# A change to a kernel

A Trainium2 kernel in Tile for eight cores. Each change is traced through the code before it is run; then its result is given, and at the end why.

## The inputs

From the reference program:

~~~python
D_MODEL = 2048
BATCH = 1
SEQ = 256
DEPTH = 1
GRID_W = 64
CTX_LEN = 256
RET_HEADS = 8
RET_DK = 128
RET_DV = 128
RET_CHUNK = 128
RET_W = RET_HEADS * RET_DV
MLA_HEADS = 8
MLA_Q_LORA = 512
MLA_KV_LORA = 256
MLA_NOPE = 128
MLA_ROPE = 64
MLA_DV = 128
MLA_W = MLA_HEADS * MLA_DV
Q_BLOCK = 128
MIX_W = RET_W + MLA_W
IN_SIZES = (RET_HEADS * RET_DK, RET_HEADS * RET_DK, RET_W, RET_W, MLA_Q_LORA, MLA_KV_LORA, MLA_ROPE)
IN_W = sum(IN_SIZES)
N_GROUPS = 4
EXPERTS_PER_GROUP = 8
TOP_K = 2
D_EXPERT = 512
ROPE_BASE = 10000.0
EPS = 1e-6
DEEPNORM_ALPHA = (2.0 * DEPTH) ** 0.25
DEEPNORM_BETA = (8.0 * DEPTH) ** -0.25
F32 = jnp.float32
kernel_name = 'hybrid_retention_mla_hmoe_diffusion_block'
~~~

The reference program's inputs, by name, type and shape, before any split over the cores:

~~~text
x: bfloat16 [1, 256, 2048]
c: bfloat16 [1, 2048]
ctx: bfloat16 [1, 256, 2048]
c_ctx: bfloat16 [2048]
w_ada: bfloat16 [1, 2048, 12288]
b_ada: bfloat16 [1, 12288]
w_in: bfloat16 [1, 2048, 4928]
ret_decay: bfloat16 [1, 2, 8]
ret_gn_w: bfloat16 [1, 1024]
mla_q_norm: bfloat16 [1, 512]
mla_kv_norm: bfloat16 [1, 256]
w_uq: bfloat16 [1, 512, 1536]
w_ukv: bfloat16 [1, 256, 2048]
w_o: bfloat16 [1, 2048, 2048]
ln1_w: bfloat16 [1, 2048]
ln1_b: bfloat16 [1, 2048]
router_group_w: bfloat16 [1, 2048, 4]
router_group_b: bfloat16 [1, 4]
router_expert_w: bfloat16 [1, 4, 2048, 8]
router_expert_b: bfloat16 [1, 4, 8]
expert_w_gate: bfloat16 [1, 4, 8, 2048, 512]
expert_w_up: bfloat16 [1, 4, 8, 2048, 512]
expert_w_down: bfloat16 [1, 4, 8, 512, 2048]
ln2_w: bfloat16 [1, 2048]
ln2_b: bfloat16 [1, 2048]
~~~

## The kernel

This version passes the check below. Parts that the changes do not touch are left out, as marked.

~~~python
import numpy as np
from concourse import mybir
from contextlib import ExitStack
import concourse.bass as bass
from concourse.kernels.custom_comms.mesh import (
    tile_mesh_allgather_device as allgather, tile_mesh_alltoall_device as alltoall)
G = [list(range(8))]
ALL = ("core_a", "core_b", "hbm")
BF, F16, F32 = mybir.dt.bfloat16, mybir.dt.float16, mybir.dt.float32
AF = mybir.ActivationFunctionType
OP = mybir.AluOpType
EPS = 1e-6
ALPHA = 2.0 ** 0.25
D = 2048
C = 64
RING = 20
RING2 = 6
FETCH = (5, 1, 6, 3, 48)
def input_shard_spec():
    ex = (None, ("core_a", "core_b"), "hbm", None, None)
    return {
        "expert_w_gate": ex, "expert_w_up": ex, "expert_w_down": ex,
        "w_uq": (None, None, ALL), "w_ukv": (None, None, ALL),
        "ret_decay": (None, None, ALL), "ret_gn_w": (None, ALL),
    }
# ... lines 26 to 28 left out
    def table(width):
        half = width // 2
        fr = 10000.0 ** (-np.arange(0, half, 2, dtype=np.float32) / half)
        cs, sn = [], []
        for p in (rows, cols):
            a = p[:, None].astype(np.float32) * fr[None].astype(np.float32)
            cs += [np.cos(a)]
            sn += [np.sin(a)]
        return np.concatenate(cs, 1), np.concatenate(sn, 1)
# ... lines 38 to 41 left out
def kernel(tc, ins, outs):
    nc = tc.nc
    V, A, P, T, S = nc.vector, nc.scalar, nc.gpsimd, nc.tensor, nc.sync
# ... lines 45 to 66 left out
    with ExitStack() as top:
# ... lines 68 to 74 left out
        def ps(dt=F32):
            return psp.tile([128, 512 if dt == F32 else 1024], dt, name="ps", tag="ps")
        def warm(n):
            for _ in range(n):
                w_ = ps()
                T.matmul(out=w_[:], lhsT=id16, rhs=k16[:, 0:512], start=True, stop=True)
        bulk = []
        def load(o, i, ahead=3, after=None):
            ins_ = S.dma_start(out=o, in_=i)
            if len(bulk) >= ahead:
                tc.add_manual_dep(ins_.ins, bulk[-ahead].ins.name, mybir.DependencyInfo(
                    mybir.DependencyClass.Sync, mybir.DependencyReason.DATA), reason="pace")
            if after is not None:
                tc.add_manual_dep(ins_.ins, after.ins.name, mybir.DependencyInfo(
                    mybir.DependencyClass.Sync, mybir.DependencyReason.DATA), reason="behind the exchange")
            bulk.append(ins_)
            return ins_
        def load_ada(pool, part):
            ts = []
            for hf in range(2):
                t = (pool.tile([128, 8, 256], BF, name="ada%d%d" % (part, hf), offset=4096 * (1 + 2 * part + hf)) if pool is pa
                     else wtile([128, 8, 256]))
                src = ins["w_ada"][0, :, bass.ds(pid * 256 + 2048 * part, 256)].rearrange("(p k) c -> p k c", p=128)
                load(t[:], src[:, 8 * hf:8 * hf + 8, :])
                ts.append(t)
            return ts
        xc = pa.tile([64, 2048], BF, name="xc", offset=0)
        cc = sb.tile([128, 2, 16], BF, name="cc")
        k16 = sb.tile([128, 512], F16, name="k16")
        sel = sb.tile([32, 15, 128], F16, name="csel")
        ropec = p1.tile([128, 2, 192], F32, name="ropec")
        brow = sb.tile([6, 256], BF, name="brow")
# ... lines 107 to 115 left out
        wlx = pa.tile([128, 16, 104], BF, name="wlx", offset=45056)
        load(wlx[:], i=ins["w_in"][0, :, bass.ds(pid * 104 + 4096, 104)].rearrange("(k p) c -> p k c", p=128))
        wlc = pa.tile([128, 16, 40], BF, name="wlc", offset=48384)
        load(wlc[:], ins["w_in"][0, :, bass.ds(pid * 40 + 4608, 40)].rearrange("(k p) c -> p k c", p=128))
        wuq = p1.tile([128, 4, 192], BF, name="wuq")
        load(wuq[:], ins["w_uq"][0].rearrange("(p k) c -> p k c", p=128))
        wukv = p1.tile([128, 2, 256], BF, name="wukv")
# ... lines 123 to 126 left out
        mhalf = sb.tile([128, 8], F32, name="mhalf")
        P.memset(mhalf[:], -0.5)
        dec = p1.tile([128, 2], BF, name="dec")
        P.dma_start(out=dec[:], in_=ins["ret_decay"].rearrange("a b c -> a (b c)").broadcast_to([128, 2]))
        nrm = p1.tile([128, 6], BF, name="nrm")
# ... lines 132 to 135 left out
        one16 = sb.tile([128, 128], F16, name="one16")
        P.memset(one16[:], 1.0)
        dmat = p1.tile([128, 512], F32, name="dmat")
        P.iota(dmat[:].rearrange("p (a b) -> p a b", a=2), pattern=[[-128, 2], [1, 256]], base=0, channel_multiplier=-1,
               allow_small_or_imprecise_dtypes=True)
        def rstd(o, var_eps, n):
            P.tensor_tensor(out=o, in0=var_eps, in1=mhalf[:o.shape[0], 0:n], op=OP.pow)
        KS = 128.0 ** -0.5
        dd, dm = [], []
        for sgn in (0, 1):
            a_ = p1.tile([128, 512], F32, name="dd%d" % sgn, tag="pe%d" % sgn)
            b_ = p1.tile([128, 512], F32, name="dm%d" % sgn)
            V.tensor_scalar(out=a_[:], in0=dmat[:], scalar1=0.0, scalar2=None, op0=OP.max if sgn == 0 else OP.min)
            V.tensor_scalar(out=b_[:], in0=dmat[:], scalar1=0.0, scalar2=KS, op0=OP.is_ge if sgn == 0 else OP.is_le, op1=OP.mult)
            dd.append(a_)
            dm.append(b_)
        lg = p1.tile([128, 6], F32, name="lg")
# ... lines 153 to 155 left out
        sc = pa.tile([128, 2, 16], F32, name="sc", offset=26784)
        sth = pa.tile([128, 2, 16], F32, name="sth", offset=26912)
        sh = sb.tile([128, 16, 2, 2], F16, name="sh")
        A.activation(out=sth[:], in_=cc[:], func=AF.Tanh, scale=0.5)
        st6 = pa.tile([64, 4, 6], F32, name="st6", offset=26624)
        for j in range(4):
            V.bn_stats(out=st6[:, j, :], in_=xc[:, 512 * j:512 * j + 512])
        mv = pa.tile([64, 4], F32, name="mv", offset=26752)
# ... lines 164 to 166 left out
        xn = pa.tile([64, 2048], F16, name="xn", offset=20480)
        xto = pa.tile([128, 16, 64], F16, name="xto", offset=24576)
        pt = ps(F16)
        for hf in range(2):
# ... lines 171 to 176 left out
            if hf:
                pin = V.tensor_copy(o_, pt[:, 512:1024])
            else:
                A.copy(out=o_, in_=pt[:, 0:512])
        xtg = pa.tile([128, 8, 16, 64], F16, name="xtg", offset=28672)
# ... lines 182 to 188 left out
        nlg = p1.tile([128, 4], F32, name="nlg")
        V.tensor_scalar(out=nlg[:, 0:1], in0=lg[:, 1:2], scalar1=-1.0, scalar2=None, op0=OP.mult)
        V.tensor_scalar(out=nlg[:, 2:4], in0=lg[:, 0:2], scalar1=256.0, scalar2=None, op0=OP.mult)
        dk = p1.tile([128, 4, 256], F32, name="dk")
# ... lines 193 to 195 left out
        dtmp = p1.tile([128, 512], F32, name="dtmp")
        A.activation(out=dkc, in_=dmat[:], func=AF.Exp, scale=lg[:, 0:1], bias=nlg[:, 2:3])
        A.activation(out=dtmp[:], in_=dmat[:], func=AF.Exp, scale=nlg[:, 0:1], bias=nlg[:, 3:4])
        id32 = sb.tile([128, 128], F32, name="id32")
        blk32 = sb.tile([128, 128], F32, name="blk32")
# ... lines 201 to 203 left out
        for h in range(2):
            T.matmul(out=pb_[:, 6 * h:6 * h + 6], lhsT=brow[:, 128 * h:128 * h + 128], rhs=id16[:6, :6], start=True, stop=True)
        bcol = sb.tile([128, 6, 2], F32, name="bcol")
        V.tensor_copy(bcol[:].rearrange("p j h -> p h j"), pb_[:, 0:12].rearrange("p (h j) -> p h j", h=2))
        def ada_mm(dst, ts, h, n):
            for k in range(16):
                T.matmul(out=dst, lhsT=ts[k // 8][:, k % 8, 128 * h:128 * h + 128],
                         rhs=sh[:, k, :, 0:n], start=k == 0, stop=k == 15)
        mo = pa.tile([128, 2, 2, 2], F32, name="mo", offset=27040)
# ... lines 213 to 222 left out
        modg = pa.tile([128, 8, 2, 2, 2], F32, name="modg", offset=50944)
# ... lines 224 to 234 left out
        xa = sb.tile([128, 512], F32, name="xa")
        A.activation(out=xa[:], in_=px[:], func=AF.Copy, scale=ALPHA)
        win = pa.tile([128, 16, 512], BF, name="win", offset=53248)
        def load_win(hf, after):
            for j in range(4):
                load(after=after, o=win[:, 8 * hf:8 * hf + 8, 128 * j:128 * j + 128],
                     i=ins["w_in"][0, 1024 * hf:1024 * hf + 1024, bass.ds(pid * 128 + 1024 * j, 128)].rearrange(
                         "(k p) c -> p k c", p=128))
        load_win(0, mo_in)
        xm = pa.tile([128, 16, 2, 256], F16, name="xm", offset=69632)
        eng = "VAVVAVPVVAVVAVPVVAVVAVPVVAVVAVPV"
        for k in range(16):
            for s in range(2):
# ... lines 248 to 251 left out
                if e_ == "A":
                    A.activation(out=o_, in_=i_, func=AF.Identity, bias=shf, scale=scl)
                else:
                    (V if e_ == "V" else P).tensor_scalar(out=o_, in0=i_, scalar1=scl, scalar2=shf, op0=OP.mult, op1=OP.add)
        rope = p1.tile([128, 2, 384], F32, name="rope")
        for th in range(2):
# ... lines 258 to 267 left out
        lat = pa.tile([128, 288], F16, name="lat", offset=49664)
# ... lines 269 to 277 left out
        lx = p1.tile([128, 2, 832], F16, name="lx", tag="lx")
        lc = p1.tile([128, 2, 320], F16, name="lc")
        cnk = p1.tile([128, 2048], F32, name="cnk", tag="t8a")
        cn = cnk[:, 0:1024].rearrange("p (a b) -> p a b", a=2)
        kn = cnk[:, 1024:2048].rearrange("p (a b) -> p a b", a=4)
        ckt = p1.tile([128, 2, 2048], F16, name="ckt", tag="t8b")
        cnt = ckt[:, :, 0:1024].rearrange("p l (a b) -> p l a b", a=4)
        knt = ckt[:, :, 1024:2048].rearrange("p l (a b) -> p l a b", a=2)
        qp = p1.tile([128, 2, 64], F32, name="qp")
        kp = p1.tile([128, 2, 64], F32, name="kp")
# ... lines 288 to 294 left out
        def do_rope(dst, src, th, n, nh, c0, s0):
            w = 4 * nh
            ct = rope[:, th, c0:c0 + w].unsqueeze(1).broadcast_to([128, n, w])
            t1 = p1.tile([128, 256], F32, name="rp1")
            t2 = p1.tile([128, 256], F32, name="rp2")
# ... lines 300 to 308 left out
        nrmf = p1.tile([128, 6], F32, name="nrmf")
# ... lines 310 to 318 left out
        def main_x(hf, th):
            for k in range(8 * hf, 8 * hf + 8):
                T.matmul(out=qkvg[th][:], lhsT=xm[:, k, 0, 128 * th:128 * th + 128], rhs=win[:, k, :],
                         start=k == 0, stop=k == 15)
        def main_c(hf, th):
            for k in range(8 * hf, 8 * hf + 8):
                T.matmul(out=kvc[th][:, 0:256], lhsT=xm[:, k, 1, 128 * th:128 * th + 128],
                         rhs=win[:, k, 128:384], start=k == 0, stop=k == 15)
# ... lines 327 to 330 left out
        def do_rope(dst, src, ct, st, n, w):
            t1 = p1.tile([128, 256], F32, name="rp1")
            t2 = p1.tile([128, 256], F32, name="rp2")
            t1v = t1[:, 0:n * w].rearrange("p (n w) -> p n w", n=n)
            t2v = t2[:, 0:n * w].rearrange("p (n w) -> p n w", n=n)
            V.tensor_tensor(out=t1v, in0=src, in1=ct, op=OP.mult)
            f = w // 4
            for a in range(2):
                v = [x.rearrange("p n (h a f) -> p n h a f", h=2, a=2) for x in (t2v, src, st)]
                for i in range(n) if n * 2 > 4 else [slice(0, n)]:
                    V.tensor_tensor(out=v[0][:, i, :, a, :], in0=v[1][:, i, :, 1 - a, :], in1=v[2][:, i, :, a, :], op=OP.mult)
            V.tensor_tensor(out=dst, in0=t1v, in1=t2v, op=OP.add)
        ss = p1.tile([128, 6], F32, name="ss")
        junk = p1.tile([128, 512], F32, name="junk", tag="pe1")
        junk2 = p1.tile([128, 512], F32, name="junk2", tag="pe0")
# ... lines 346 to 354 left out
        rs = p1.tile([128, 6], F32, name="rs")
        rstd(rs[:, 0:2], ss[:, 0:2], 2)
        kpc = p1.tile([128, 2, 64], F32, name="kpc")
# ... lines 358 to 361 left out
        for i in (0, 1, 4, 5, 2, 3):
            s_, n = srcs[i]
            if i in (0, 1, 4):
                V.tensor_scalar(out=cn[:, i] if i < 2 else kn[:, i - 2], in0=s_, scalar1=rs[:, i:i + 1], scalar2=None, op0=OP.mult)
            else:
                A.activation(out=kn[:, i - 2], in_=s_, func=AF.Copy, scale=rs[:, i:i + 1])
        pha.close()
        ring = phr.enter_context(tc.sbuf_pool(name="ring", bufs=1, reuse_waits="tile"))
        slot = [0]
        order = list(range(RING)) + list(range(8)) + [RING + i for i in range(RING2)]
        order += list(range(8, RING)) + (list(range(RING + RING2)) * 8)
        def wtile(shape):
            o = order[slot[0]]
            pool, o = (ring, o) if o < RING else (rings[0], o - RING)
            t = pool.tile(shape, BF, name="ew%d" % slot[0], offset=4096 * o)
            slot[0] += 1
            return t
        rings = []
        ada25 = [load_ada(ring, j) for j in (2, 3, 4)]
        wo = p1.tile([128, 2, 2048], BF, name="wo")
# ... lines 382 to 384 left out
        gnw = p1.tile([128, 128], BF, name="gnw")
        S.dma_start(out=gnw[:], in_=ins["ret_gn_w"].broadcast_to([128, 128]))
        lrow = p1.tile([4, 4, 512], BF, name="lrow")
        for i, nm in enumerate(("ln1_w", "ln1_b", "ln2_w", "ln2_b")):
            S.dma_start(out=lrow[:, i, :], in_=ins[nm][0].rearrange("(q c) -> q c", q=4))
        rb = sb.tile([32, 36], BF, name="rb")
        S.dma_start(out=rb[:, 0:4], in_=ins["router_group_b"][0:1, :].broadcast_to([32, 4]))
        S.dma_start(out=rb[:, 4:36], in_=ins["router_expert_b"].rearrange("o g e -> o (g e)").broadcast_to([32, 32]))
        rwg = sb.tile([128, 4, 4, 4], BF, name="rwg")
        rwe = sb.tile([128, 4, 4, 4, 8], BF, name="rwe")
# ... lines 395 to 398 left out
        def weights():
            for kind, e in (("gu", 0), ("gu", 1), ("d", 0), ("gu", 2), ("d", 1), ("d", 2), ("gu", 3), ("d", 3)):
                for gu, nm in enumerate(("expert_w_gate", "expert_w_up") if kind == "gu" else ()):
                    for c4 in range(4):
                        w = wtile([128, 4, 512])
                        load(w[:], ins[nm][0, 0, e, 512 * c4:512 * c4 + 512].rearrange("(k p) f -> p k f", p=128))
                        chunks[e, gu, c4] = w
                        yield
                for c4 in range(4 if kind == "d" else 0):
                    if e > 1:
                        w = wtile([128, 4, 512])
                        load(w[:], ins["expert_w_down"][0, 0, e, :, 512 * c4:512 * c4 + 512].rearrange("(k p) f -> p k f", p=128))
                    else:
                        w = wtile([128, 2048])
                        load(w[:], ins["expert_w_down"][0, 0, e, 128 * c4:128 * c4 + 128])
# ... lines 414 to 416 left out
        def fetch(n, after=None):
            i = len(bulk)
            for _, _ in zip(range(n), stream):
                pass
            if after is not None:
                tc.add_manual_dep(bulk[i].ins, after.ins.name, mybir.DependencyInfo(
                    mybir.DependencyClass.Sync, mybir.DependencyReason.DATA), reason="behind the exchange")
        fetch(FETCH[0])
        def mod_cols(j, ts):
            p_ = ps()
            for h in range(2):
                ada_mm(p_[:, 2 * h:2 * h + 2].unsqueeze(2), ts, h, 1)
            c_ = sb.tile([128, 2], F32, name="mc%d" % j)
            pv_ = p_[:, 0:4].rearrange("p (h l) -> p h l", h=2)
            V.tensor_tensor(out=c_[:], in0=pv_[:, :, 0], in1=bcol[:, j], op=OP.add)
            if j == 4:
                V.scalar_tensor_tensor(out=c_[:], in0=c_[:], scalar=1.0, in1=pv_[:, :, 1], op0=OP.add, op1=OP.add)
            else:
                V.tensor_tensor(out=c_[:], in0=c_[:], in1=pv_[:, :, 1], op=OP.add)
            return c_
        mrg = p1.tile([8, 4, 256], F32, name="mrg")
        def mod_rows(cols, name):
            n = len(cols)
            mrow = p1.tile([1, 1024], F32, name=name, tag="t8a")
            for i2 in range(0, n, 2):
                p_ = ps()
                for i in range(i2, min(n, i2 + 2)):
                    for h in range(2):
                        o0 = 256 * (i - i2) + 128 * h
                        T.transpose(out=p_[0:1, o0:o0 + 128], in_=cols[i][:, h:h + 1], identity=id32[:])
                w_ = 256 * min(2, n - i2)
                A.copy(out=mrow[:, 256 * i2:256 * i2 + w_], in_=p_[0:1, 0:w_])
            return mrow
        def spread(row, name):
            hl = p1.tile([8, 2, 256], F16, name="hl" + name)
            P.tensor_copy(hl[:, 0], row)
            P.tensor_tensor(out=hl[:, 1], in0=row, in1=hl[:, 0], op=OP.subtract)
            p_ = ps()
            for b in range(2):
                for l in range(2):
                    T.matmul(out=p_[:, 256 * b:256 * b + 256], lhsT=sel[0:8, 5 + b], rhs=hl[:, l], start=l == 0, stop=l == 1)
            t = sb.tile([128, 512], F32, name=name)
            A.copy(out=t[:], in_=p_[:])
            return t[:]
        def spread_ln(i):
            pw_ = ps()
            T.matmul(out=pw_[:], lhsT=sel[0:4, 4], rhs=lrow[:, i], start=True, stop=True)
            t = sb.tile([128, 512], BF, name="lnw%d" % i)
            A.copy(out=t[:], in_=pw_[:])
            lnw.append(t)
        lnw = []
        def split(dst, src, w):
            A.activation(out=dst[:, 0], in_=src, func=AF.Copy, scale=w)
            V.scalar_tensor_tensor(out=dst[:, 1], in0=src, scalar=w, in1=dst[:, 0], op0=OP.mult, op1=OP.subtract)
# ... lines 471 to 479 left out
        kpt = p1.tile([64, 512], F32, name="kpt")
# ... lines 481 to 498 left out
        qn = p1.tile([128, 256], F32, name="qn")
# ... lines 500 to 504 left out
        kno = p1.tile([128, 512], F32, name="kno")
# ... lines 506 to 512 left out
        qpt = p1.tile([64, 256], F32, name="qpt")
# ... lines 514 to 516 left out
        qk = p1.tile([128, 2, 2, 128], F16, name="qk")
        kc = p1.tile([128, 2, 128], F16, name="kc")
        vv = p1.tile([128, 4, 128], F16, name="vv")
        sg = p1.tile([128, 2, 128], F32, name="sg")
        tg = p1.tile([128, 2, 128], F32, name="tg")
        def rope_main(th):
            A.copy(out=vv[:, 2 + th, :], in_=qkvg[th][:, 256:384])
            A.activation(out=tg[:, th], in_=qkvg[th][:, 384:512], func=AF.Tanh, scale=0.5)
            do_rope(qk[:, th], qkvg[th][:, 0:256].rearrange("p (n w) -> p n w", n=2),
                    rope[:, th, 0:128].unsqueeze(1).broadcast_to([128, 2, 128]),
                    rope[:, th, 128:256].unsqueeze(1).broadcast_to([128, 2, 128]), 2, 128)
        rope_main(0)
        pp = p1.tile([128, 2, 512], F16, name="pp")
        SCL = 192.0 ** -0.5
        psc = [ps(), ps()]
        mxs, pes = [], []
        def scores(th):
            T.matmul(out=psc[th][:], lhsT=qn[:, 128 * th:128 * th + 128], rhs=kno[:], start=True, stop=False)
            T.matmul(out=psc[th][:], lhsT=qpt[:, 128 * th:128 * th + 128], rhs=kpt[:], start=False, stop=True)
            mx = p1.tile([128, 8], F32, name="mx", tag="mx%d" % th)
            V.tensor_reduce(out=mx[:, 0:1], in_=psc[th][:], axis=mybir.AxisListType.X, op=OP.max)
            V.tensor_scalar(out=mx[:, 1:2], in0=mx[:, 0:1], scalar1=-SCL, scalar2=None, op0=OP.mult)
            pe_ = p1.tile([128, 512], F32, name="pe_", tag="pe%d" % th)
            A.activation(out=pe_[:], in_=psc[th][:], func=AF.Exp, scale=SCL, bias=mx[:, 1:2], accum_out=mx[:, 2:3])
            mxs.append(mx)
            pes.append(pe_)
# ... lines 543 to 559 left out
        qkt = p1.tile([128, 768], F16, name="qkt")
        A.copy(out=qkt[:], in_=pq[:, 0:768])
        vm = p1.tile([128, 4, 128], F16, name="vm")
# ... lines 563 to 569 left out
        pt_s = p1.tile([128, 4, 256], F16, name="pt_s")
# ... lines 571 to 574 left out
        at = p1.tile([128, 4, 256], F16, name="at")
        for j2 in range(2):
            pa_ = ps()
            for j in range(2):
                T.matmul(out=pa_[:, 256 * j:256 * j + 256], lhsT=qkt[:, 256 + 128 * (2 * j2 + j):384 + 128 * (2 * j2 + j)],
                         rhs=qkt[:, 0:256], start=True, stop=True)
            V.tensor_tensor(out=at[:, 2 * j2:2 * j2 + 2].rearrange("p a b -> p (a b)"), in0=pa_[:],
                            in1=dk[:, 2 * j2:2 * j2 + 2].rearrange("p a b -> p (a b)"), op=OP.mult)
# ... lines 583 to 591 left out
        mixT = p1.tile([128, 2, 256], F16, name="mixT")
# ... lines 593 to 596 left out
        ret = p1.tile([128, 2, 128], F16, name="ret")
        m2 = p1.tile([128, 2, 4], F32, name="m2")
        on = p1.tile([128, 2, 128], F32, name="on")
        for th in range(2):
            s6 = p1.tile([128, 6], F32, name="s6", tag="s6%d" % th)
# ... lines 602 to 605 left out
        for th in range(2):
            V.scalar_tensor_tensor(out=on[:, th], in0=po[:, 128 * th:128 * th + 128], scalar=m2[:, th, 0:1], in1=sg[:, th],
                                   op0=OP.subtract, op1=OP.mult)
        for th in range(2):
            V.tensor_scalar(out=ret[:, th], in0=on[:, th], scalar1=m2[:, th, 3:4], scalar2=None, op0=OP.mult)
        mcols += [mod_cols(4, ada25[2]), mod_cols(5, ada25[3])]
        pr = ps(F16)
        for th in range(2):
            T.transpose(out=pr[:, 128 * th:128 * th + 128], in_=ret[:, th], identity=id16)
        V.tensor_copy(mixT[:, 0], pr[:, 0:256])
        mrow = mod_rows(mcols, "mrow")
        part = p1.tile([128, 4, 2, 512], F16, name="part")
        recv = p1.tile([128, 4, 2, 512], F16, name="recv", tag="t8b")
        g2b = sb.tile([128, 4, 512], F16, name="g2b")
        g2h = sb.tile([8, 256], F16, name="g2h")
        def spread_gate2(q):
            pg2 = ps()
            for b in range(2):
                T.matmul(out=pg2[:, 256 * b:256 * b + 256], lhsT=sel[0:8, 7 + 2 * q + b], rhs=g2h[:], start=True, stop=True)
            A.copy(out=g2b[:, q], in_=pg2[:])
        with tc.collective(replica_groups=G, shared_outs=[mrg[:], recv[:]], sems=5, stream="wo") as cc_:
            i1 = cc_.remote_dma_broadcast_einops(mrg[:].rearrange("r j c -> r (j c)"), mrow[:],
                                                 remote_sem=cc_.sems[0], repeat="R p f -> S (R p) f")
            i2 = []
            for n in range(4):
                for th in range(2):
                    pw = ps()
                    for j in range(2):
                        T.matmul(out=pw[:], lhsT=mixT[:, j, 128 * th:128 * th + 128], rhs=wo[:, j, 512 * n:512 * n + 512],
                                 start=j == 0, stop=j == 1)
                    if th % 2:
                        pin = A.copy(out=part[:, n, th], in_=pw[:])
                    else:
                        V.tensor_copy(part[:, n, th], pw[:])
                i2.append(cc_.remote_dma_broadcast_einops(recv[:, n], part[:, n], remote_sem=cc_.sems[1 + n],
                                                          rearrange="R (S tl) th c -> S (R tl) th c", sizes={"tl": 16}))
                if n == 0:
                    fetch(FETCH[1], pin)
            cc_.wait_inc(cc_.sems[0], i1, acquire=[mrg[:]])
            gate1 = spread(mrg[:, 0], "gate1")
            spread_ln(0)
            for i in range(1, 4):
                spread_ln(i)
            shift2, scale2 = spread(mrg[:, 1], "shift2"), spread(mrg[:, 2], "scale2")
            P.tensor_copy(g2h[:], mrg[:, 3])
            mix = ps()
            for n in range(4):
                cc_.wait_inc(cc_.sems[1 + n], i2[n], acquire=[recv[:, n]])
                for th in range(2):
                    T.matmul(out=mix[32 * n:32 * n + 32, :], lhsT=sumk[:, 32 * th:32 * th + 32], rhs=recv[:, n, th],
                             start=th == 0, stop=th == 1, skip_group_check=True, tile_position=(0, 32 * n))
        phb.close()
        p2 = ph2.enter_context(tc.sbuf_pool(name="p2", bufs=1, side=right, reuse_waits="tile"))
        rings.append(ph2.enter_context(tc.sbuf_pool(name="ring2", bufs=1, side=right, reuse_waits="tile")))
        fetch(FETCH[2], pin)
        rwf = p2.tile([128, 4, 4, 36], F32, name="rwf")
        V.tensor_copy(rwf[:, :, :, 0:4], rwg[:])
        for g in range(4):
            V.tensor_copy(rwf[:, :, :, 4 + 8 * g:12 + 8 * g], rwe[:, g])
        ida = p2.tile([128, 128], F32, name="ida")
        V.tensor_scalar(out=ida[:], in0=id32[:], scalar1=ALPHA, scalar2=None, op0=OP.mult)
        epsc = p2.tile([128, 1], F32, name="epsc")
        P.memset(epsc[:], EPS)
        def norm_stats(u, pieces=1, before=None):
            s6 = p2.tile([128, 2, 6], F32, name="ls6", tag="ls6")
            m = p2.tile([128, 8], F32, name="lm", tag="lm")
            w = 512 // pieces
            for i in range(pieces):
                if before:
                    before(i)
                V.bn_stats(out=s6[:, i], in_=u[:, w * i:w * i + w])
            V.bn_aggr(out=m[:, 0:2], in_=s6[:, 0:pieces])
            V.scalar_tensor_tensor(out=m[:, 1:2], in0=m[:, 0:1], scalar=m[:, 0:1], in1=m[:, 1:2], op0=OP.mult, op1=OP.add)
            pb = ps()
            T.matmul(out=pb[:, 0:2], lhsT=blk32[:], rhs=m[:, 0:2], start=True, stop=True)
            V.scalar_tensor_tensor(out=m[:, 5:6], in0=pb[:, 0:1], scalar=pb[:, 0:1], in1=epsc[:], op0=OP.mult, op1=OP.subtract)
            V.tensor_scalar(out=m[:, 2:3], in0=pb[:, 1:2], scalar1=m[:, 5:6], scalar2=None, op0=OP.subtract)
            rstd(m[:, 3:4], m[:, 2:3], 1)
            V.tensor_copy(m[:, 4:5], pb[:, 0:1])
            return m[:, 4:5], m[:, 3:4]
        def spread_all_gate2():
            for q in range(4):
                spread_gate2(q)
        def affine_norm(dst, u, w, b, between=None):
            mu, rs_ = norm_stats(u)
            if between:
                between()
            tmp = p2.tile([128, 512], F32, name="tmp", tag="tmp")
            V.scalar_tensor_tensor(out=tmp[:], in0=u, scalar=mu, in1=w, op0=OP.subtract, op1=OP.mult)
            V.scalar_tensor_tensor(out=dst, in0=tmp[:], scalar=rs_, in1=b, op0=OP.mult, op1=OP.add)
        u = p2.tile([128, 512], F32, name="u")
        h = p2.tile([128, 512], F32, name="h")
        V.tensor_tensor(out=u[:], in0=mix[:], in1=gate1, op=OP.mult)
        V.tensor_tensor(out=u[:], in0=u[:], in1=xa[:], op=OP.add)
        affine_norm(h[:], u[:], lnw[0][:], lnw[1][:], spread_all_gate2)
        t32 = p2.tile([128, 512], F32, name="t32")
        t16 = p2.tile([128, 512], F16, name="t16")
        affine_norm(t32[:], h[:], scale2, shift2)
        warm(4)
        t16i = V.tensor_copy(t16[:], t32[:])
        fetch(FETCH[3], t16i)
        tg_ = p2.tile([128, 4, 2, 512], F16, name="tgath", tag="q8a")
        allgather(tc, tg_[:].rearrange("p q h c -> p (q h) c"), t16[:], "R (a tl) c -> S (R tl) a c",
                  sizes={"tl": 16}, replica_groups=G, stream="tg")
        ptt = ps()
        for j in range(4):
            T.transpose(out=ptt[:, 128 * j:128 * j + 128], in_=t32[:].rearrange("p (f j) -> p j f", j=4)[:, j], identity=id32[:])
        warm(1)
        ttT = p2.tile([128, 4, 128], F32, name="ttT")
        A.copy(out=ttT[:].rearrange("p j q -> p (j q)"), in_=ptt[:])
        plg = ps()
        for q in range(4):
            for j in range(4):
                T.matmul(out=plg[:32, 0:36], lhsT=ttT[:, j, 32 * q:32 * q + 32],
                         rhs=rwf[:, q, j, :], start=q == 0 and j == 0, stop=q == 3 and j == 3)
        warm(18)
        lgt = p2.tile([32, 36], F32, name="lgt")
        V.tensor_tensor(out=lgt[:], in0=plg[:32, 0:36], in1=rb[:], op=OP.add)
        rt = p2.tile([32, 16], F32, name="rt")
        oh = p2.tile([32, 2, 4], F32, name="oh")
        em = p2.tile([32, 4, 8], F32, name="em")
        ex = p2.tile([32, 32], F32, name="ex")
        s2 = p2.tile([32, 32], F32, name="s2")
        gt = p2.tile([32, 32], F32, name="gt")
        emf = em[:].rearrange("p g e -> p (g e)")
        X = mybir.AxisListType.X
        V.tensor_reduce(out=rt[:, 0:1], in_=lgt[:, 0:4], axis=X, op=OP.max, negate=True)
        V.tensor_scalar(out=oh[:, 0], in0=lgt[:, 0:4], scalar1=rt[:, 0:1], scalar2=0.0, op0=OP.add, op1=OP.is_equal)
        A.activation(out=rt[:, 4:8], in_=lgt[:, 0:4], func=AF.Exp, bias=rt[:, 0:1], accum_out=rt[:, 1:2])
        V.tensor_scalar(out=oh[:, 1], in0=oh[:, 0], scalar1=-1.0, scalar2=1e30, op0=OP.add, op1=OP.mult)
        V.tensor_tensor(out=em[:], in0=lgt[:, 4:36].rearrange("p (g e) -> p g e", g=4),
                        in1=oh[:, 0].unsqueeze(2).broadcast_to([32, 4, 8]), op=OP.mult)
        V.tensor_tensor(out=em[:], in0=em[:], in1=oh[:, 1].unsqueeze(2).broadcast_to([32, 4, 8]), op=OP.add)
        V.max(out=rt[:, 8:16], in_=emf)
        V.tensor_scalar(out=ex[:], in0=emf, scalar1=rt[:, 8:9], scalar2=None, op0=OP.subtract)
        A.activation(out=ex[:], in_=ex[:], func=AF.Exp)
        V.tensor_scalar(out=s2[:], in0=emf, scalar1=rt[:, 9:10], scalar2=None, op0=OP.is_ge)
        V.scalar_tensor_tensor(out=s2[:], in0=ex[:], scalar=1.0, in1=s2[:], op0=OP.mult, op1=OP.mult, accum_out=rt[:, 2:3])
        V.tensor_tensor(out=rt[:, 2:3], in0=rt[:, 2:3], in1=rt[:, 1:2], op=OP.mult)
        V.reciprocal(out=rt[:, 3:4], in_=rt[:, 2:3])
        gti = V.tensor_scalar(out=gt[:], in0=s2[:], scalar1=rt[:, 3:4], scalar2=None, op0=OP.mult)
        fetch(FETCH[4], gti)
        gx = p2.tile([128, 2, 4], F32, name="gx")
        alltoall(tc, gx[:], gt[:], "R (th tl) (S e) -> S (R tl) th e", sizes={"th": 2, "e": 4}, replica_groups=G, stream="gx")
        zero = p2.tile([128, 512], F16, name="zero")
        P.memset(zero[:], 0.0)
        mk = p2.tile([128, 8], F16, name="mk")
        gxv = gx[:].rearrange("p a b -> p (a b)")
        V.tensor_scalar(out=mk[:], in0=gxv, scalar1=0.0, scalar2=None, op0=OP.is_gt)
        ppos = ps()
        T.matmul(out=ppos[:, 0:8], lhsT=tri16, rhs=mk[:], start=True, stop=False, skip_group_check=True)
        T.matmul(out=ppos[:, 4:8], lhsT=one16[:], rhs=mk[:, 0:4], start=False, stop=True, skip_group_check=True)
        pos = p2.tile([128, 8], F32, name="pos")
        for th in range(2):
            T.matmul(out=ppos[:, 8:12], lhsT=one16[:], rhs=mk[:, 4 * th:4 * th + 4], start=th == 0, stop=th == 1,
                     skip_group_check=True)
        V.tensor_scalar(out=pos[:], in0=mk[:], scalar1=-1024.0, scalar2=1024.0, op0=OP.mult, op1=OP.add)
        V.tensor_tensor(out=pos[:], in0=pos[:], in1=ppos[:, 0:8], op=OP.add)
        selt = p2.tile([128, 8, 64], F16, name="sel")
        selg = p2.tile([128, 8, 64], F16, name="selg")
        V.tensor_tensor(out=selt[:], in0=iota16.unsqueeze(1).broadcast_to([128, 8, 64]),
                        in1=pos[:].unsqueeze(2).broadcast_to([128, 8, 64]), op=OP.is_equal)
        V.tensor_tensor(out=selg[:], in0=selt[:], in1=gxv.unsqueeze(2).broadcast_to([128, 8, 64]), op=OP.mult)
        over = p2.tile([1, 1], mybir.dt.int32, name="over")
        V.tensor_reduce(out=over[:], in_=ppos[0:1, 8:12], axis=X, op=OP.max)
        tsel = p2.tile([128, 16, 256], F16, name="tsel", tag="q8b")
        tgv = tg_[:]
        for k2 in range(8):
            pg = ps()
            for k in range(2):
                for th in range(2):
                    T.matmul(out=pg[:, 256 * k:256 * k + 256], lhsT=tgv[:, k2 // 2, th, 128 * ((2 * k2 + k) % 4):128 * ((2 * k2 + k) % 4) + 128],
                             rhs=selt[:, 4 * th:4 * th + 4].rearrange("p a b -> p (a b)"), start=th == 0, stop=th == 1)
            o_ = tsel[:, 2 * k2:2 * k2 + 2].rearrange("p a b -> p (a b)")
            if k2 % 2:
                A.copy(out=o_, in_=pg[:])
            else:
                V.tensor_copy(o_, pg[:])
        psg = ps(F16)
        sgt = p2.tile([128, 2, 2, 128], F16, name="sgt")
        for pr_ in range(2):
            for th in range(2):
                T.transpose(out=psg[:, 256 * pr_ + 128 * th:256 * pr_ + 128 * th + 128],
                            in_=selg[:, 4 * th + 2 * pr_:4 * th + 2 * pr_ + 2].rearrange("p a b -> p (a b)"), identity=id16)
        V.tensor_copy(sgt[:].rearrange("p a b c -> p (a b c)"), psg[:, 0:512])
        ysel = p2.tile([128, 2, 2048], F16, name="ysel")
        ypart = p2.tile([128, 2, 4, 512], F16, name="ypart", tag="q8d")
        recv2 = p2.tile([128, 4, 2, 512], F16, name="recv2", tag="q8b")
        ypre = p2.tile([128, 4, 2, 512], F16, name="ypre")
        def down(e, n, hid, c0=0, w=512):
            py = ps()
            o64 = slice(64 * (e % 2), 64 * (e % 2) + 64)
            for ft in range(4):
                rhs = (chunks[e, 2, n][:, ft, c0:c0 + w] if e > 1 else
                       chunks[e, 2, ft][:, 512 * n + c0:512 * n + c0 + w])
                T.matmul(out=py[o64, 0:w], lhsT=hid[:, ft, :], rhs=rhs, start=ft == 0, stop=ft == 3)
            V.tensor_tensor(out=ysel[o64, e // 2, 512 * n + c0:512 * n + c0 + w], in0=py[o64, 0:w],
                            in1=g2b[o64, n, c0:c0 + w], op=OP.mult)
        hids = {}
        def gate_up(e):
            pgu = ps()
            T.matmul(out=pgu[:], lhsT=id16, rhs=zero[:], start=True, stop=False, skip_group_check=True)
            for gu in range(2):
                for c4 in range(4):
                    for ft in range(4):
                        for k in range(4 * c4, 4 * c4 + 4):
                            T.matmul(out=pgu[:, 256 * gu + 64 * ft:256 * gu + 64 * ft + 64],
                                     lhsT=chunks[e, gu, c4][:, k % 4, 128 * ft:128 * ft + 128],
                                     rhs=tsel[:, k, 64 * e:64 * e + 64], start=False, stop=k == 15, skip_group_check=True)
                if gu == 0:
                    th_ = p2.tile([128, 256], F32, name="th_", tag="th_")
                    A.activation(out=th_[:], in_=pgu[:, 0:256], func=AF.Tanh, scale=0.5)
            V.scalar_tensor_tensor(out=th_[:], in0=th_[:], scalar=1.0, in1=pgu[:, 0:256], op0=OP.add, op1=OP.mult)
            hid = p2.tile([128, 4, 64], F16, name="hid", tag="hid%d" % (e % 2))
            V.scalar_tensor_tensor(out=hid[:].rearrange("p a b -> p (a b)"), in0=th_[:], scalar=0.5,
                                   in1=pgu[:, 256:512], op0=OP.mult, op1=OP.mult)
            hids[e] = hid
        gate_up(0)
        gate_up(1)
        for n in range(4):
            down(0, n, hids[0])
        gate_up(2)
        for n in range(4):
            down(1, n, hids[1])
        tc.mark_branch_hint_location("fits", "LikelyTaken", engines=[mybir.EngineType.PE, mybir.EngineType.DVE,
                                                                    mybir.EngineType.Activation, mybir.EngineType.Pool])
        for n in range(4):
            for th in range(2):
                py = ps()
                T.matmul(out=py[:], lhsT=sgt[:, 0, th], rhs=ysel[:, 0, 512 * n:512 * n + 512], start=True, stop=True)
                A.copy(out=ypre[:, n, th], in_=py[:])
            down(2, n, hids[2])
        ET = mybir.EngineType
        flag = nc.values_load(over[:], engines=[ET.PE, ET.DVE, ET.Activation, ET.Pool], min_val=0, max_val=256,
                              skip_runtime_bounds_check_because="a count of tokens is at most 256")
        with tc.If(flag > C, label="fits"):
            wx = [p2.tile([128, 2, 2048], BF, name="wx")]
            fx = p2.tile([128, 4096], F16, name="fx", tag="q8d")
            hx = p2.tile([128, 4, 192], F16, name="hx", tag="ttT")
            sgx = p2.tile([128, 2, 2, 128], F16, name="sgx", tag="t32")
            yx = p2.tile([128, 2, 512], F16, name="yx", tag="u")
            thx = p2.tile([128, 384], F32, name="thx", tag="tmp")
            tx = fx[:, 0:3072].rearrange("p (k s) -> p k s", k=16)
            sx = fx[:, 3072:3456].rearrange("p (t s) -> p t s", t=2)
            sxg = fx[:, 3456:3840].rearrange("p (t s) -> p t s", t=2)
            post = pos[:].rearrange("p (t e) -> p e t", t=2)
            gxt = gxv.rearrange("p (t e) -> p e t", t=2)
            V.tensor_scalar(out=pos[:], in0=pos[:], scalar1=-float(C), scalar2=None, op0=OP.add)
            nx = [0]
            def fetchx(shape, src):
                w = wx[0][:, nx[0] % 2].rearrange("p (a b) -> p a b", a=shape[0])
                nx[0] += 1
                P.dma_start(out=w, in_=src)
                return w
            for e in range(4):
                for j in range(3):
                    V.tensor_tensor(out=sx[:, :, 64 * j:64 * j + 64], in0=iota16.unsqueeze(1).broadcast_to([128, 2, 64]),
                                    in1=post[:, e].unsqueeze(2).broadcast_to([128, 2, 64]), op=OP.is_equal)
                    V.tensor_scalar(out=post[:, e], in0=post[:, e], scalar1=-64.0, scalar2=None, op0=OP.add)
                V.tensor_tensor(out=sxg, in0=sx, in1=gxt[:, e].unsqueeze(2).broadcast_to([128, 2, 192]), op=OP.mult)
                pz = ps(F16)
                for th in range(2):
                    T.transpose(out=pz[:, 128 * th:128 * th + 128], in_=sxg[:, th, 0:128], identity=id16)
                    T.transpose(out=pz[0:64, 256 + 128 * th:384 + 128 * th], in_=sxg[:, th, 128:192], identity=id16)
                V.tensor_copy(sgx[:, 0].rearrange("p t s -> p (t s)"), pz[:, 0:256])
                V.tensor_copy(sgx[0:64, 1].rearrange("p t s -> p (t s)"), pz[0:64, 256:512])
                for k in range(16):
                    pg = ps()
                    for th in range(2):
                        T.matmul(out=pg[:, 0:192], lhsT=tgv[:, k // 4, th, 128 * (k % 4):128 * (k % 4) + 128],
                                 rhs=sx[:, th], start=th == 0, stop=th == 1)
                    A.copy(out=tx[:, k], in_=pg[:, 0:192])
                for f2 in range(2):
                    pgx = [ps(), ps()]
                    for gu, nm in enumerate(("expert_w_gate", "expert_w_up")):
                        for ft in (2 * f2, 2 * f2 + 1):
                            w = fetchx([16, 128], ins[nm][0, 0, e, :, 128 * ft:128 * ft + 128].rearrange(
                                "(k p) f -> p k f", p=128))
                            for k in range(16):
                                T.matmul(out=pgx[gu][:, 192 * (ft % 2):192 * (ft % 2) + 192], lhsT=w[:, k], rhs=tx[:, k],
                                         start=k == 0, stop=k == 15)
                    A.activation(out=thx[:], in_=pgx[0][:, 0:384], func=AF.Tanh, scale=0.5)
                    V.scalar_tensor_tensor(out=thx[:], in0=thx[:], scalar=1.0, in1=pgx[0][:, 0:384], op0=OP.add, op1=OP.mult)
                    V.scalar_tensor_tensor(out=hx[:, 2 * f2:2 * f2 + 2].rearrange("p a s -> p (a s)"), in0=thx[:], scalar=0.5,
                                           in1=pgx[1][:, 0:384], op0=OP.mult, op1=OP.mult)
                for n in range(4):
                    w = fetchx([4, 512], ins["expert_w_down"][0, 0, e, :, 512 * n:512 * n + 512].rearrange(
                        "(k p) f -> p k f", p=128))
                    for g, m in ((0, 128), (1, 64)):
                        py = ps()
                        for ft in range(4):
                            T.matmul(out=py[0:m, :], lhsT=hx[:, ft, 128 * g:128 * g + m], rhs=w[:, ft], start=ft == 0, stop=ft == 3)
                        V.tensor_tensor(out=yx[0:m, g], in0=py[0:m, :], in1=g2b[0:m, n], op=OP.mult)
                    for th in range(2):
                        py = ps()
                        for g, m in ((0, 128), (1, 64)):
                            T.matmul(out=py[:], lhsT=sgx[0:m, g, th], rhs=yx[0:m, g], start=g == 0, stop=g == 1)
                        V.tensor_tensor(out=ypre[:, n, th], in0=py[:], in1=ypre[:, n, th], op=OP.add)
        gate_up(3)
        hid = hids[3]
        acc = ps()
        T.matmul(out=acc[:], lhsT=ida[:], rhs=h[:], start=True, stop=False, skip_group_check=True)
        pieces = ((0, 0, 512), (1, 0, 512), (2, 0, 512), (3, 0, 256), (3, 256, 256))
        ob = p2.tile([128, 512], BF, name="ob")
        og = p2.tile([128, 4, 2, 512], BF, name="og", tag="q8a")
        ogv = og[:].rearrange("p q h c -> p (q h) c")
        with tc.collective(replica_groups=G, shared_outs=[recv2[:]], sems=5, stream="y") as cc_:
            incs = []
            def combine(i):
                n, c0, w = pieces[i]
                cs = slice(c0, c0 + w)
                for th in range(2):
                    py = ps()
                    T.matmul(out=py[:, 0:w], lhsT=sgt[:, 1, th], rhs=ysel[:, 1, 512 * n + c0:512 * n + c0 + w],
                             start=True, stop=True)
                    if th and i < 2:
                        yt = p2.tile([128, 512], F16, name="yt", tag="yt")
                        A.copy(out=yt[:], in_=py[:])
                        P.tensor_tensor(out=ypart[:, th, n], in0=yt[:], in1=ypre[:, n, th], op=OP.add)
                    else:
                        V.tensor_tensor(out=ypart[:, th, n, cs], in0=py[:, 0:w], in1=ypre[:, n, th, cs], op=OP.add)
                incs.append(cc_.remote_dma_broadcast_einops(recv2[:, n, :, cs], ypart[:, :, n, cs], remote_sem=cc_.sems[i],
                                                            rearrange="R (S tl) th c -> S (R tl) th c", sizes={"tl": 16}))
            def ysum(i):
                n, c0, w = pieces[i]
                cs = slice(c0, c0 + w)
                cc_.wait_inc(cc_.sems[i], incs[i], acquire=[recv2[:, n, :, cs]])
                for th in range(2):
                    T.matmul(out=acc[32 * n:32 * n + 32, cs], lhsT=sumk[:, 32 * th:32 * th + 32],
                             rhs=recv2[:, n, th, cs], start=False, stop=th == 1, skip_group_check=True,
                             tile_position=(0, 32 * n))
            down(3, 0, hid)
            for i in range(5):
                if i < 4:
                    n, c0, w = pieces[i + 1]
                    down(3, n, hid, c0, w)
                combine(i)
            for i in range(3):
                ysum(i)
            mu, rs_ = norm_stats(acc[:], 2, lambda i: ysum(3 + i))
        tmp = p2.tile([128, 512], F32, name="tmp", tag="tmp")
        with tc.collective(replica_groups=G, shared_outs=[og[:]], sems=2, stream="og") as cc_:
            incs = []
            for hf in range(2):
                cs = slice(256 * hf, 256 * hf + 256)
                V.scalar_tensor_tensor(out=tmp[:, cs], in0=acc[:, cs], scalar=mu, in1=lnw[2][:, cs], op0=OP.subtract, op1=OP.mult)
            for hf in range(2):
                cs = slice(256 * hf, 256 * hf + 256)
                V.scalar_tensor_tensor(out=ob[:, cs], in0=tmp[:, cs], scalar=rs_, in1=lnw[3][:, cs], op0=OP.mult, op1=OP.add)
                incs.append(cc_.remote_dma_broadcast_einops(ogv[:, :, cs], ob[:, cs], remote_sem=cc_.sems[hf],
                                                            repeat="R (a tl) c -> S (R tl) a c", sizes={"tl": 16}))
            for hf in range(2):
                cs = slice(256 * hf, 256 * hf + 256)
                cc_.wait_inc(cc_.sems[hf], incs[hf], acquire=[og[:, :, :, cs]])
                for th in range(2):
                    (S if th else A).dma_start(
                        out=out[0, 128 * th:128 * th + 128, :].rearrange("p (q c) -> p q c", q=4)[:, :, cs],
                        in_=og[:, :, th, cs])
        for st in (ph2, phr):
            st.close()
~~~

## The check

Each version is built for the chip and then run in the instruction-level simulator with its race detector on. The run must end, and the outputs must be finite and agree with the reference within bounds. A version can fail by a data race, a semaphore race, a deadlock, NaN or inf, wrong values, a read of memory that it has not written, or a refusal by the build. The simulator fills memory that was never written with NaN and refuses most reads of bytes that still belong to an earlier tile. Tile gives a tile its slot at its first write; tiles of one tag take their slots in the order in which the code first writes them, while other ready work may be reordered; a deadlock over slots is found when the kernel is built. The race detector takes semaphore waits and drains, with what follows from them, as order. Queue order serves between TensorE's matmuls and transposes, except in the row-tile case below; on another engine it does not order a compute instruction's write after an earlier compute instruction's read, whatever the distance. It also counts as data races, when nothing orders them, two engines on one PSUM bank and 32-partition quadrant, reads included; two matmuls from different row tiles of one tiling mode into one bank and quadrant; and two Pool instructions in which different Q7 cores both read or both write the same 16 partitions, the cores being counted from each operand's start partition. A wait on an engine's compute instruction covers its earlier compute instructions. Most reads of SBUF or PSUM bytes last written under another tensor's name are refused, padding included.

## Change 1, to the kernel above

~~~diff
--- before.py
+++ after.py
@@ -807,6 +807,7 @@
             T.matmul(out=pgu[:], lhsT=id16, rhs=zero[:], start=True, stop=False, skip_group_check=True)
             for gu in range(2):
                 for c4 in range(4):
+                    warm(2 if e == 3 else 0)
                     for ft in range(4):
                         for k in range(4 * c4, 4 * c4 + 4):
                             T.matmul(out=pgu[:, 256 * gu + 64 * ft:256 * gu + 64 * ft + 64],
@@ -835,6 +836,8 @@
                 T.matmul(out=py[:], lhsT=sgt[:, 0, th], rhs=ysel[:, 0, 512 * n:512 * n + 512], start=True, stop=True)
                 A.copy(out=ypre[:, n, th], in_=py[:])
             down(2, n, hids[2])
+        acc = ps()
+        T.matmul(out=acc[:], lhsT=ida[:], rhs=h[:], start=True, stop=False, skip_group_check=True)
         ET = mybir.EngineType
         flag = nc.values_load(over[:], engines=[ET.PE, ET.DVE, ET.Activation, ET.Pool], min_val=0, max_val=256,
                               skip_runtime_bounds_check_because="a count of tokens is at most 256")
@@ -903,8 +906,6 @@
                         V.tensor_tensor(out=ypre[:, n, th], in0=py[:], in1=ypre[:, n, th], op=OP.add)
         gate_up(3)
         hid = hids[3]
-        acc = ps()
-        T.matmul(out=acc[:], lhsT=ida[:], rhs=h[:], start=True, stop=False, skip_group_check=True)
         pieces = ((0, 0, 512), (1, 0, 512), (2, 0, 512), (3, 0, 256), (3, 256, 256))
         ob = p2.tile([128, 512], BF, name="ob")
         og = p2.tile([128, 4, 2, 512], BF, name="og", tag="q8a")
~~~

### Trace

1. The hunks.
 - `gate_up`: `warm(2 if e == 3 else 0)` at the head of every `c4` trip, adding [128, 512] F32 tiles of tag "ps" (one bank each), written by TensorE from `id16` and `k16`.
 - Before `values_load`: `acc = ps()` and its opening matmul `ida` × `h`, start=True.
 - After `gate_up(3)`: those same two lines removed. No semaphore, SBUF tile or shape changes.

2. Trips of the warm loop. For e = 0, 1, 2 the argument is 0, so `range(0)` adds nothing. For e = 3 there are 2 × 4 trips of 2 matmuls, so 16 new tiles. First trip (gu 0, c4 0): the zero matmul has opened `pgu`, then two warm matmuls, then k = 0..3 for ft = 0. Middle (gu 1, c4 0): two more, after the `Tanh` read has been traced. Last (gu 1, c4 3): two more, then k = 12..15. Each tile has one writer and no reader, so it is released on its own matmul.

3. Does a warm start=True clear the bits of `pgu`? The Trainium skill's PSUM page limits the clear to the 2 KiB bank of the output. `pgu` is live until its last Vector read of `pgu[:, 256:512]`, and F32 × 512 is exactly one bank, so `w_` lies in another. The partial sums in `pgu` survive.

4. Operands: `k16` comes from `sb`, is [128, 512] F16 and is sliced 0:512. `warm(18)` already reads the same bytes and `id16` after `phb.close()`. Nothing printed between there and `gate_up(3)` writes them or closes `sb`. The output is 512 fp32 columns in PSUM, F16 operands, K = 128: legal.

5. Do the warm writes meet another engine? During gu = 1 ScalarE may be reading `pgu[:, 0:256]`; the warm tile is in a different bank. A bank last read by `V.tensor_tensor(out=ypre...)` or `A.copy` reaches `w_` only through slot release, for which Tile puts the wait on the first write. TensorE after TensorE in a bank needs no more than queue order; all are full 128-row matmuls except the `sgx[0:m]` ones with m = 64 inside the If. Those products are read by Vector before their slot is released, so a semaphore separates them too.

6. Are `ida` and `h` written, and still held, at the new place? `V.tensor_scalar(out=ida[:]...)` and `affine_norm(h[:], ...)` come well before. Neither has a shared tag. The If borrows "q8d", "ttT", "t32", "u" and "tmp": `u` is dead by then, and `h` has its own tag. placeholder The same value is read.

7. Does the If disturb `acc`? Its start=True matmuls go to `pz`, `pg`, `pgx[0]`, `pgx[1]`, `py`, all separate tiles while `acc` is live. `acc` stays live until the final `V.scalar_tensor_tensor` reads. Both branch outcomes leave its bits set over 512 columns and four quadrants, so `ysum`, start=False, adds α·h plus the sums. In the former position nothing wrote `acc` between opening and `ysum` either; the value is the same.

8. Can the longer life starve tag "ps"? The pool's count is in omitted lines. By hand in the If: `acc`, then `pgx[0]` and `pgx[1]` together, that is 3; with `pg` or `py`, 2. In `gate_up(3)`: `acc`, `pgu`, one `w_`, that is 3, the rest being overlap. Would a strict rotation come back to `acc`? Later code has 5 `down` plus 10 `combine` tiles plus `pb` first written with `acc` open, 16 tiles; eight banks cannot rotate past it, so slots come from the free ones. No wait of any of these tiles depends on the release of `acc`. First-write order also holds: `acc` is written immediately after its call, after the `py` tiles of `down(2, ...)`.

9. Column tiles and readers: `ysum` writes `acc[32n:32n+32]` at `tile_position=(0, 32 * n)`, K = 128, row tile 0 for all n, as the opener spans all rows. `bn_stats` of half 0 against `ysum(4)` is one tile, two engines, and Tile serialises the bank. Nothing added touches either collective's semaphores, nor `over`, which is written before `values_load`.

10. Weighing: the riskiest new access is the `acc` bank left open across the If and sixteen start=True matmuls. It is closed by `acc = ps()` owning a whole bank until its last reader in the "og" block. No fault was met; the forecast is that the check passes.

Verdict before the run: it passes the check (chance of passing: 94 in 100).

### Result

The version deadlocked.

~~~text
concourse.bass_interp.DeadlockException: Deadlock detected!
Tile ps_1953 (needed by I-1938, BassTileConditionalBlock from kernel.py::844) is waiting for a slot of tag 'ps' (without tag= or offset=, a tile's tag is its name) of pool 'ps' (bufs=8); only 1 of that tag's slots is held (by ps_1930), but this control-flow block can't start until as many are free as its body uses.
If the tiles on a line above must be live at the same time, raise bufs= for their tag or give some of them another tag.
Core 0, ins I-3179, InstMatmult from kernel.py::807 deadlocked waiting for instruction I-1938, BassTileConditionalBlock from kernel.py::844 to start in instruction I-3179
Core 0, ins I-3179, InstMatmult from kernel.py::807 deadlocked waiting for instruction I-3175, InstMatmult from kernel.py::905 to start in instruction I-3179
Core 0, ins I-3181, InstMatmult from kernel.py::80 deadlocked waiting for instruction I-3179, InstMatmult from kernel.py::807 to start in instruction I-3181
Core 0, ins I-3183, InstMatmult from kernel.py::80 deadlocked waiting for instruction I-3181, InstMatmult from kernel.py::80 to start in instruction I-3183
Core 0, ins I-3184, InstMatmult from kernel.py::813 deadlocked waiting for instruction I-3175, InstMatmult from kernel.py::905 to start in instruction I-3184
Core 0, ins I-3184, InstMatmult from kernel.py::813 deadlocked waiting for instruction I-3179, InstMatmult from kernel.py::807 to start in instruction I-3184
Core 0, ins I-3184, InstMatmult from kernel.py::813 deadlocked waiting for instruction I-3183, InstMatmult from kernel.py::80 to start in instruction I-3184
Core 0, ins I-3185, InstMatmult from kernel.py::813 deadlocked waiting for instruction I-3184, InstMatmult from kernel.py::813 to start in instruction I-3185
Core 0, ins I-3185, InstMatmult from kernel.py::813 deadlocked waiting for instruction I-3175, InstMatmult from kernel.py::905 to start in instruction I-3185
[cut]
~~~

## Trying a fix

The message says that the conditional block of line 844 cannot start until as many "ps" slots are free as its body uses. The tag has 8, and only one is held, by `ps_1930`. So the body's count must be 8, and 7 are free. The tile still held at `tc.If` is `acc`: the change opens it just before `values_load`, and its last readers are in the "og" block. Those readers come after `gate_up(3)`, whose line 807 matmul I-3179 waits for I-1938, so the block waits on a release that lies behind it. Step 8 counted only tiles alive together. A repair must leave no "ps" tile open across the If. Opening `acc` after it, before `gate_up(3)`, keeps an early opening and all warm matmuls. No other printed tile spans the If. The message's tail is cut.

~~~diff
--- before.py
+++ after.py
@@ -837,6 +837,4 @@
                 A.copy(out=ypre[:, n, th], in_=py[:])
             down(2, n, hids[2])
-        acc = ps()
-        T.matmul(out=acc[:], lhsT=ida[:], rhs=h[:], start=True, stop=False, skip_group_check=True)
         ET = mybir.EngineType
         flag = nc.values_load(over[:], engines=[ET.PE, ET.DVE, ET.Activation, ET.Pool], min_val=0, max_val=256,
@@ -905,4 +903,6 @@
                             T.matmul(out=py[:], lhsT=sgx[0:m, g, th], rhs=yx[0:m, g], start=g == 0, stop=g == 1)
                         V.tensor_tensor(out=ypre[:, n, th], in0=py[:], in1=ypre[:, n, th], op=OP.add)
+        acc = ps()
+        T.matmul(out=acc[:], lhsT=ida[:], rhs=h[:], start=True, stop=False, skip_group_check=True)
         gate_up(3)
         hid = hids[3]
~~~

At the If every "ps" tile written earlier can be released without anything behind the block, so its 8 slots come free. First-write order keeps `acc` behind the body's tiles. Afterwards `acc`, `pgu` and one warm tile need 3 of 8 banks, and no further block follows in the printed code. The new risk is `acc` held through `gate_up(3)`, with sixteen start=True matmuls nearby; each has its own bank. A pass is likely. Chance of passing: 94 in 100.

The patched version passed the check.

The run confirms that opening `acc` after the If, with the warm matmuls kept, passes; the patched version was not run on a chip. It cures the fault and gives up the opening before the branch. "A repair must leave no "ps" tile open" is too strong: a body using 7 slots would also fit. "No other printed tile spans the If" holds only for tag "ps": `h` spans it. Step 8 also counted 16 later tiles.

## Why change 1 failed

By the message, a conditional block starts only when as many slots of a tag are free as its body uses. The body writes 37 "ps" tiles per expert (1 `pz`, 16 `pg`, 4 in `pgx`, 16 `py`), or 148 for four, enough to use every slot. Before the change `acc` was opened only after the If, so every earlier "ps" tile could be released first.

On a chip. The build stops while the instructions are being ordered, so no program exists and nothing reaches a chip.

The trace in hindsight. Step 8 went wrong. It asked the right question, "Can the longer life starve tag "ps"?", and for the If it answered with the peak of simultaneously live tiles. That assumed the If takes slots one at a time, as straight-line code does. Tile schedules an If as one discrete unit.

The sentence "No wait of any of these tiles depends on the release of `acc`" missed the wait that decides the case, the block's own. Two printed facts pointed there: the number of "ps" tiles the body writes, and that every reader of `acc` stands behind the If.

Step 7 checked `acc` across the If for values and bits alone. Step 10 named the right access and closed it with bank ownership, which is what held the slot. Step 5's "all are full 128-row matmuls" is also too wide: `spread_gate2` multiplies with `sel[0:8, ...]`. That plays no part here.

To carry over. When a change leaves a tile's first write ahead of a `tc.If` and its last reader behind it, count the slots of that tag the body uses as one claim at entry, and add every tile of the tag held across that the body does not use. The sum, with a held tile that the body itself uses counted once, must not exceed the tag's `bufs`; peak liveness inside the body is not the measure.
